# A change to a kernel

A Trainium2 kernel in raw Bass. Each change is traced through the code before it is run; then its result is given, and at the end why.

## The inputs

From the reference program:

~~~python
D_MODEL = 2048
BATCH = 1
SEQ = 512
DEPTH = 1
CHUNK = 64
N_MIXERS = 2
EPS = 1e-6
SSM_EXPAND = 2
D_INNER = SSM_EXPAND * D_MODEL
SSM_HEADDIM = 64
SSM_HEADS = D_INNER // SSM_HEADDIM
SSM_GROUPS = 8
SSM_HEADS_PER_GROUP = SSM_HEADS // SSM_GROUPS
SSM_STATE = 128
SSM_CONV = 4
SSD_CHUNK = CHUNK
CONV_DIM = D_INNER + 2 * SSM_GROUPS * SSM_STATE
SSM_IN = D_INNER + CONV_DIM + SSM_HEADS
DT_MIN = 1e-3
DT_MAX = 1e-1
POOL_EXPAND = 2
D_POOL = POOL_EXPAND * D_MODEL
POOL_WINDOWS = (2, 4, 8, 16)
POOL_GROUPS = len(POOL_WINDOWS)
POOL_GROUP_DIM = D_POOL // POOL_GROUPS
D_MIX = D_MODEL
D_RNN = D_MIX // 2
RNN_BLOCKS = 16
RNN_BLOCK = D_RNN // RNN_BLOCKS
CONV_WIDTH = 4
LRU_C = 8.0
MLA_HEADS = 8
QK_NOPE = 128
QK_ROPE = 64
V_HEAD = 128
D_ATT = MLA_HEADS * V_HEAD
Q_LORA = 512
KV_LORA = 512
ROPE_THETA = 10000.0
Q_BLOCK = 128
IN_SPLITS = (D_RNN, D_RNN, Q_LORA, KV_LORA, QK_ROPE, D_ATT)
D_IN = D_RNN + D_RNN + Q_LORA + KV_LORA + QK_ROPE + D_ATT
ADA_SCALE = 0.5
def setup_inputs(seed=0):
    out = dict(first_inputs(seed))
    for name, value in second_inputs(seed + 1).items():
        if name != "x":
            out[name + "_2"] = value
    return out
def setup_inputs(seed=0):
    import zlib
    import numpy as np
    out = dict(_drawn_inputs(seed))
    spreads = {}
    factors = {'ssm_conv_b': 5.634,
     'b_ada_2': 5.668,
     'conv_b_2': 8.0,
     'b_rg_a_2': 200.0,
     'b_rg_x_2': 64.0,
     'q_a_norm_2': 8.0,
     'w_uq_2': 3.723,
     'kv_a_norm_2': 8.0,
     'q_norm_nope_2': 8.0,
     'q_norm_rope_2': 8.0,
     'k_norm_nope_2': 8.0,
     'k_norm_rope_2': 8.0,
     'w_rg_a_2': 2.772}
    for name, (base, spread) in spreads.items():
        noise = np.random.default_rng([zlib.crc32(name.encode()), seed]).standard_normal(out[name].shape)
        drawn = base * np.exp(spread * noise) if base else spread * noise
        out[name] = __import__('jax').numpy.asarray(drawn.astype(out[name].dtype))
    for name, factor in factors.items():
        out[name] = (out[name] * factor).astype(out[name].dtype)
    return out
~~~

## The kernel

This version passes the check below. Parts that the changes do not touch are left out, as marked.

~~~python
from contextlib import ExitStack
import numpy as np
import concourse.bass as bass
from concourse import mybir
F32 = mybir.dt.float32
F32R = mybir.dt.float32r
I32 = mybir.dt.int32
ALU = mybir.AluOpType
ACT = mybir.ActivationFunctionType
AX_X = mybir.AxisListType.X
P = 128
SEQ = 512
NT = SEQ // P
D = 2048
KB = D // P
EPS = 1e-6
D_INNER = 4096
GROUPS = 8
HPG = 8
HD = 64
HEADS = GROUPS * HPG
STATE = 128
TAPS = 4
CONV_DIM = D_INNER + 2 * GROUPS * STATE
CONV_BLOCKS = CONV_DIM // P
GB = D_INNER // GROUPS // P
Q = P
NQ = SEQ // Q
RING = 4
UKT = 4
UCOL = 256
UNIT = UKT * UCOL
# ... lines 33 to 35 left out
DT_UNITS = KB // UKT
ADA = 3 * D
ADA_COLS = ADA // GROUPS
ROW_CONV_W = (0, 48, 128, 176)
ROW_LN, ROW_QA, ROW_KVA = 96, 112, 116
ROW_NORM = 224
# ... lines 42 to 47 left out
NOPE, ROPE, VH = 128, 64, 128
QH = NOPE + ROPE
PAIRS = ATT_HEADS // 2
LORA_KB = 4
COL_QKV, COL_KR, COL_GA = 2048, 3072, 3136
LRU_C = 8.0
SM_SCALE = float(QH) ** -0.5
SERIES_TO = 0.25
# ... lines 56 to 61 stand in the diff
L_OUT1 = 1 + GROUPS * (GU // RING + 2)
U_RNN = U_OUT1 + OUT_PANELS * OUT1_UPP
RNN_PANELS, QKV_PANELS, GA_PANELS = 8, 4, 4
U_QKV = U_RNN + RNN_PANELS * UPP
U_GA = U_QKV + QKV_PANELS * UPP
U_KR = U_GA + GA_PANELS * UPP
U_PAIR = U_KR + DT_UNITS
U_OUT2 = U_PAIR + PAIRS * 4
U_END = U_OUT2 + OUT_PANELS * OUT2_UPP
def landed_before(unit):
    return L_OUT1 + (unit - U_OUT1) // RING
LRU_STEPS = 18
PAIR_STEPS = 21
# ... lines 75 to 80 stand in the diff
    def done(self, instruction):
        instruction.then_inc(self.sem, 1)
        self.n += 1
    def wait(self, behind=0):
# ... lines 85 to 92 left out
def columns(ap, start, size):
    return ap[:, bass.ds(start, size)]
def build_program(nc, x, ln_g, final_g, ssm_w_in, ssm_conv_w, ssm_conv_b, ssm_dt_bias, ssm_a_log, ssm_d,
# ... lines 96 to 99 left out
    with ctx:
# ... lines 101 to 105 left out
        def sb(name, shape, dt=F32, scope=ctx):
            return scope.enter_context(nc.sbuf_tensor(name, shape, dt))
        cs_rows = nc.dram_tensor("cs_rows", (HEADS, SEQ), F32).ap()
        y_rows = nc.dram_tensor("y_rows", (D_INNER, SEQ), F32).ap()
        x1_rows = nc.dram_tensor("x1_rows", (SEQ, D), F32).ap()
        x1n_rows = nc.dram_tensor("x1n_rows", (SEQ, D), F32).ap()
        ada_part = nc.dram_tensor("ada_part", (P, ADA), F32).ap()
        ps = ctx.enter_context(nc.psum_tensor("ps", [P, 8, 512], F32))
        w_raw = sb("w_raw", [P, RING, UNIT])
# ... lines 115 to 118 left out
        cols = sb("cols", [P, 4 * P])
        ysq = sb("ysq", [P, SEQ])
        small = sb("small", [P, 64])
        yrs, x1ss, x1rs = small[:, 0:4], small[:, 4:8], small[:, 8:12]
# ... lines 123 to 130 stand in the diff
        dcol = sb("dcol", [P, HEADS // 2], F32, scope1)
        convc = sb("convc", [P, TAPS + 1, CONV_BLOCKS], F32, scope1)
        prep = sb("prep", [P, 3 * NT, HEADS], F32, scope1)
        silu_c = sb("silu_c", [P, KB], F32, scope1)
        th_c = sb("th_c", [P, KB], F32, scope1)
# ... lines 136 to 142 left out
        alog_b = sb("alog_b", [P, HEADS], F32, scope_x)
        dtv = [sb(f"dtv{i}", [P, NT, HEADS], F32, scope_x) for i in range(6)]
# ... lines 145 to 153 stand in the diff
        th = sb("th", [P, 2, 2, SEQ], F32, scope_g)
        csb = sb("csb", [P, 2, HPG, Q], F32, scope_g)
        seg = sb("seg", [P, HPG, Q], F32, scope_g)
        xdt = sb("xdt", [P, HPG, HD], F32, scope_g)
        xw = sb("xw", [P, HPG, HD], F32, scope_g)
        ytok = sb("ytok", [P, GB, P], F32, scope_g)
        state = sb("state", [P, HPG, HD], F32, scope_g)
        btok = sb("btok", [P, P], F32, scope_g)
        cbm = sb("cbm", [P, P], F32, scope_g)
        yt = sb("yt", [P, GB, SEQ], F32, scope_g)
        ytmp = sb("ytmp", [P, SEQ], F32, scope_g)
        gprep = sb("gprep", [P, 3 * NT, HPG], F32, scope_g)
        gconv = sb("gconv", [P, TAPS + 1, 6], F32, scope_g)
        gd = sb("gd", [P, GB], F32, scope_g)
        wa = sb("wa", [P, 2 * HPG], F32, scope_g)
        we = sb("we", [P, 2 * HPG], F32, scope_g)
        scope_g.close()
        scope1.close()
        gateb = sb("gateb", [P, D])
# ... lines 173 to 183 stand in the diff
        qkvc = sb("qkvc", [P, 2 * LORA_KB, SEQ], F32, scope2)
        scope_f = ExitStack()
# ... lines 186 to 193 left out
        c_hi = sb("c_hi", [P, 2 * LORA_KB, SEQ], F32R, scope_a)
        c_lo = sb("c_lo", [P, 2 * LORA_KB, SEQ], F32R, scope_a)
        q_tok = sb("q_tok", [P, NT, 2, QH], F32, scope_a)
        kv_tok = sb("kv_tok", [P, NT, 2, NOPE + VH], F32, scope_a)
        sqt = sb("sqt", [P, NT, 2, QH], F32, scope_a)
# ... lines 199 to 216 left out
        y2_hi = sb("y2_hi", [P, KB, SEQ], F32R, scope_z)
        y2_lo = sb("y2_lo", [P, KB, SEQ], F32R, scope_z)
        xo = sb("xo", [P, NT, TCOL], F32, scope_z)
        oo = sb("oo", [P, NT, TCOL], F32, scope_z)
# ... lines 221 to 252 left out
        unit_used = sem("unit_used")
# ... lines 254 to 267 left out
        z_acc_freed = sem("z_acc_freed")
        z_tanh_ready = sem("z_tanh_ready")
        conv_summed = sem("conv_summed")
# ... lines 271 to 284 left out
        yt_free = sem("yt_free")
# ... lines 286 to 289 left out
        ada_stored = sem("ada_stored")
# ... lines 291 to 294 left out
        y_in_landed = [sem(f"y_in_landed{i}") for i in range(2)]
        y_hi_ready = sem("y_hi_ready")
        y_lo_ready = sem("y_lo_ready")
        x_in_landed = sem("x_in_landed")
        d_bank_done = sem("d_bank_done")
        d_bank_freed = sem("d_bank_freed")
        x1_free = sem("x1_free")
# ... lines 302 to 377 left out
        x_tok = x[0].rearrange("(t p) n -> p t n", p=P)
        x1_tok = x1_rows.rearrange("(t p) n -> p t n", p=P)
# ... lines 380 to 387 left out
        def walk(eng, body, steps=None, per=0):
            body(0, False, True)
            with eng.Fori(1, GROUPS) as g:
                if steps:
                    steps.enter(g, per)
                body(g, True, True)
            if steps:
                steps.leave(GROUPS - 1, per)
            body(GROUPS, True, False)
        @block.sync
        def _(sp):
# ... lines 399 to 423 left out
            for u in range(DT_UNITS):
                sp.dma_start(unit_ap(w_raw, u, HEADS), w_in_rows[:, u * UKT:(u + 1) * UKT,
                             D_INNER + CONV_DIM:]).then_inc(raw_landed[u], 16)
            sp.wait_ge(unit_used, DT_UNITS)
            sp.wait_ge(cs_stored, 16)
            def body(g, prev, cur):
                if not cur:
                    return
                for u in range(GU):
# ... lines 433 to 435 left out
                    dst = unit_ap(w_raw, s)
                    src = w_in_rows[:, kq * UKT:(kq + 1) * UKT, :]
                    if p == 0:
                        loads = [(dst[:, :, h * P:(h + 1) * P], src,
                                  g * P + 2 * D_INNER + h * GROUPS * P, P) for h in range(2)]
                    elif p == 3:
                        loads = [(dst[:, k:k + 2, :], src[:, k:k + 2, :], g * GB * P, UCOL) for k in (2, 0)]
                    else:
                        at = (D_INNER if p < 3 else 0) + (p - 1) % 2 * UCOL
                        loads = [(dst, src, g * GB * P + at, UCOL)]
                    wait = sp.snap(g * GU + u + DT_UNITS - RING + 1) if prev else u + DT_UNITS - RING + 1
                    loads = [(to, rows_, sp.snap(at) if prev else at, n) for to, rows_, at, n in loads]
                    sp.wait_ge(lo_ready, wait)
                    for to, rows_, at, n in loads:
                        sp.dma_start(to, rows_[:, :, bass.ds(at, n)]).then_inc(raw_landed[s], 16)
                    if u < KB:
                        ada_at = sp.snap(g * ADA_COLS) if prev else 0
                        used = sp.snap(g * KB + u - 1) if prev else u - 1
                        if u >= 2 or prev:
                            sp.wait_ge(ada_used, used)
                        sp.dma_start(ada_raw[:, u % 2, :],
                                     w_ada_rows[:, u, bass.ds(ada_at, ADA_COLS)]
                                     ).then_inc(ada_landed[u % 2], 16)
            walk(sp, body)
            def load(unit, slot, view, src):
                sp.wait_ge(lo_ready, unit)
                sp.dma_start(view, src).then_inc(raw_landed[slot], 16)
# ... lines 463 to 480 stand in the diff
                for u in range(UPP):
                    n = unit + u - RING + 1
                    load(n if isinstance(n, int) else sp.snap(n), u % RING, unit_ap(w_raw, u % RING),
                         w2_rows[:, u * UKT:(u + 1) * UKT, bass.ds(at, UCOL)])
            load_panel(0, U_RNN, 0)
# ... lines 486 to 491 stand in the diff
            sp.dma_start(fgb[:], final_g.partition_broadcast(P)).then_inc(fgb_landed, 16)
            sp.dma_start(rt_i[:], positions_2[0].rearrange("(t p) -> p t", p=P),
# ... lines 494 to 501 left out
            with sp.Fori(1, RNN_PANELS) as i:
                load_panel(i, i * UPP + U_RNN, i * UCOL)
            with sp.Fori(0, QKV_PANELS) as i:
                load_panel(i, i * UPP + U_QKV, i * UCOL + COL_QKV)
            with sp.Fori(0, GA_PANELS) as i:
                load_panel(i, i * UPP + U_GA, i * UCOL + COL_GA)
            for u in range(DT_UNITS):
                load(U_KR + u - RING + 1, u, unit_ap(w_raw, u, ROPE),
# ... lines 510 to 512 left out
            with sp.Fori(0, PAIRS) as i:
                for u in range(4):
                    cols_, rows_ = (2 * QH, uq_rows) if u < 2 else (TCOL, ukv_rows)
                    n = sp.snap(i * 4 + (U_PAIR + u - RING + 1))
                    at = sp.snap(i * cols_)
                    load(n, u, tok_view(w_raw, u, cols_),
                         rows_[:, u % 2 * TKT:(u % 2 + 1) * TKT, bass.ds(at, cols_)])
            w_rows = w_out_2[0].rearrange("(k p) n -> p k n", p=P)
            def out2_units(i, us):
                fixed = isinstance(i, int)
                at = i * TCOL if fixed else sp.snap(i * TCOL)
                for u in us:
                    n = i * OUT2_UPP + (U_OUT2 + u - RING + 1)
                    load(n if fixed else sp.snap(n), u % RING, tok_view(w_raw, u % RING),
                         w_rows[:, u * TKT:(u + 1) * TKT, bass.ds(at, TCOL)])
            def out2_rest(i):
                fixed = isinstance(i, int)
                at = i * TCOL if fixed else sp.snap(i * TCOL)
                n = i + 1 if fixed else sp.snap(i + 1)
                sp.wait_ge(xo_free, n)
                sp.dma_start(xo[:], x1n_tok[:, :, bass.ds(at, TCOL)]).then_inc(xo_landed, 16)
                out2_units(i, range(RING, OUT2_UPP))
            out2_units(0, range(RING))
            sp.wait_ge(unit_used, U_OUT2)
            sp.wait_ge(head_read, ATT_HEADS)
            sp.sem_inc(xo_free, 1)
# ... lines 539 to 543 left out
        def _(pool):
# ... lines 545 to 561 left out
            pool.sem_inc(consts_made, 1)
# ... lines 563 to 565 left out
            nc.gpsimd.memset(xraw[:], 0.0).then_inc(pads_zeroed, 1)
            def load_cs(g, c):
                src = cs_rows[bass.ds(g * HPG, HPG), c * Q:(c + 1) * Q]
# ... lines 569 to 571 left out
            pool.sem_inc(yt_free, 1)
            def body(g, prev, cur):
                gp = g - 1
                if prev:
# ... lines 576 to 578 left out
                    if cur:
# ... lines 580 to 582 left out
                if cur:
                    pool.wait_ge(ada_used, g * KB + KB)
                    pool.dma_start(columns(ada_part, g * ADA_COLS, ADA_COLS), ada_acc[:]).then_inc(ada_stored, 16)
                if prev:
                    pool.wait_ge(yt_ready, gp * NQ + NQ)
                    pool.wait_ge(z_acc_freed, 2 * g)
                    nc.gpsimd.tensor_tensor(yt[:], yt[:], gz[:], ALU.mult).then_inc(gated, 1)
                    pool.wait_ge(gated, g)
                    pool.dma_start(y_rows[bass.ds(gp * GB * P, GB * P), :].rearrange("(b p) n -> p b n", p=P),
# ... lines 592 to 594 left out
                        st.wait()
                        st.done(nc.gpsimd.tensor_tensor(ysq[:], ysq[:], ytmp[:], ALU.add))
                        st.wait()
# ... lines 598 to 610 stand in the diff
            pool.sem_inc(gates_free, 1)
            with pool.Fori(0, RNN_BLOCKS) as j:
                pool.wait_ge(gates_free, j + 1)
                for kind, w in enumerate((w_rg_a_2, w_rg_x_2)):
                    for h in range(2):
                        pool.dma_start(wblk[h * 64:(h + 1) * 64, kind, h * 64:(h + 1) * 64],
                                       w[0, bass.ds(j * 2 + h, 1), :, :].rearrange("o i j -> (o i) j")
                                       ).then_inc(wblk_landed, 16)
            pool.wait_ge(unit_used, U_PAIR)
# ... lines 620 to 631 left out
            with pool.Fori(0, PAIRS) as g:
# ... lines 633 to 649 left out
                nc.gpsimd.tensor_tensor(qpe[:, :, :, 0:ROPE // 2], rt[0][:], rt[1][:], ALU.subtract)
# ... lines 651 to 654 left out
        def _(act):
# ... lines 656 to 667 left out
            def hi(g, u):
# ... lines 669 to 673 left out
                else:
                    act.wait_ge(raw_landed[s], (g * 7 + 1 + 2 + u // RING + u // (3 * UPP)) * 16)
                    act.wait_ge(unit_used, before - RING + 1)
                    n = UNIT
                nc.scalar.activation(w_hi[:, s, 0:n], w_raw[:, s, 0:n], ACT.Copy).then_inc(hi_ready, 1)
            for u in range(DT_UNITS):
                hi(None, u)
            for kb in range(KB):
                act.wait_ge(x_turned, kb + 1)
                nc.scalar.activation(hn_hi[:, kb, :], ps[:, kb % 8, :], ACT.Copy,
                                     scale=cols[:, ROW_LN + kb:ROW_LN + kb + 1]).then_inc(hn_hi_ready, 1)
            act.wait_ge(dt_abs_ready, 1)
            nc.scalar.activation(dtv[1][:], dtv[1][:], ACT.Exp, scale=-1.0)
# ... lines 687 to 691 left out
            def take_raw(g, j):
                act.wait_ge(unit_used, g * GU + (j + 1) * UPP + DT_UNITS)
                if not isinstance(g, int) or g:
                    act.wait_ge(conv_summed, g * 3)
                b = 2 * (j % 2)
                nc.scalar.activation(xraw[:, 2 * j:2 * j + 2, 3:], ps[:, b:b + 2, :], ACT.Copy
                                     ).then_inc(x_acc_freed, 1)
            def conv_tanh(g, j):
                act.wait_ge(conv_summed, g * 3 + j + 1)
                if j == 0 and (not isinstance(g, int) or g):
                    act.wait_ge(z_acc_freed, g * 2)
# ... lines 703 to 706 left out
            def z_tanh(g, j):
                act.wait_ge(unit_used, g * GU + (4 + j) * UPP + DT_UNITS)
                act.wait_ge(conv_done, g * 3 + 2 + j)
                b = 2 * (1 - j)
                nc.scalar.activation(th[:, 1 - j, :, :], ps[:, b:b + 2, :], ACT.Tanh, scale=0.5
# ... lines 712 to 717 left out
            def body(g, prev, cur):
                gp = g - 1
                for u in range(GU):
                    if cur:
                        hi(g, u)
                    if prev and u == 2:
# ... lines 724 to 756 stand in the diff
                act.wait_ge(x1t_landed[t], 16)
                nc.scalar.activation(xh[:, t, :], x1t[:, t, :], ACT.Square, accum_out=x1ss[:, t:t + 1]
# ... lines 759 to 769 left out
            for kb in range(KB):
                act.wait_ge(h_mod_ready, kb + 1)
                nc.scalar.activation(h_hi[:, kb, :], adab[:, kb % 4 * SEQ:(kb % 4 + 1) * SEQ], ACT.Copy
                                     ).then_inc(h_hi_ready, 1)
            act.wait_ge(lru_abs_ready, 1)
            nc.scalar.activation(le[1][:], le[1][:], ACT.Exp, scale=-1.0).then_inc(lru_exp_ready, 1)
# ... lines 776 to 780 left out
            def panels(part, unit, count, dst, lru=None):
                fb = part * 8
                with act.Fori(0, count) as i:
                    for u in range(UPP):
                        if u == UPP - 1:
                            act.wait_ge(f_bank_done, i + (part * 4 + 1))
                            nc.scalar.activation(dst[:, bass.ds(i * 2, 1), :], ps[:, 0:1, :], ACT.Copy
                                                 ).then_inc(f_bank_freed, 1)
                            act.wait_ge(unit_used, i * UPP + (unit + UPP))
                            nc.scalar.activation(dst[:, bass.ds(i * 2 + 1, 1), :], ps[:, 1:2, :], ACT.Copy
                                                 ).then_inc(f_bank_freed, 1)
                        split_hi(i * UPP + (unit + RING + u), u, i + (landed_before(unit) + 2))
# ... lines 793 to 795 left out
                        if u == 1:
                            act.wait_ge(gates_summed, i + (lru + 1))
                            nc.scalar.activation(lt[1][:], ps[:, 4, :], ACT.Tanh, bias=lc[:, 5:6], scale=0.5)
                            nc.scalar.activation(lt[2][:], ps[:, 5, :], ACT.Tanh, bias=lc[:, 6:7], scale=0.5
                                                 ).then_inc(gates_free, 1)
                            nc.scalar.activation(lt[3][:], gr[:, bass.ds(j, 1), :].rearrange("p o n -> p (o n)"),
                                                 ACT.Tanh, scale=0.5).then_inc(gates_ready, 1)
# ... lines 803 to 815 left out
            act.wait_ge(unit_used, U_PAIR)
# ... lines 817 to 830 left out
            def pair(g, prev, cur):
                gp = g - 1
                for k in range(8):
                    if cur and k in (2, 4):
                        to, n, r = (q_tok, 2 * QH, rsq) if k == 2 else (kv_tok, TCOL, rskv)
                        act.wait_ge(unit_used, g * 4 + (U_PAIR + k))
# ... lines 837 to 865 left out
                if cur:
# ... lines 867 to 870 left out
                    nc.scalar.activation(qpt[:], ps[:, 4, :], ACT.Copy).then_inc(qk_ready, 1)
# ... lines 872 to 876 left out
            act.wait_ge(unit_used, U_OUT2)
            for b in range(KB):
                src = xr[:, b, :] if b < 8 else ga[:, b - 8, :]
                nc.scalar.activation(y2_hi[:, b, :], src, ACT.Copy).then_inc(y2_hi_ready, 1)
            def out2_panel(i, last):
# ... lines 882 to 886 left out
                act.dma_start(out_tok[:, :, bass.ds(i * TCOL, TCOL)], oo[:]).then_inc(out_stored, 16)
# ... lines 888 to 890 left out
            act.wait_ge(out_stored, 16 * (OUT_PANELS + 1))
        @block.vector
        def _(dve):
# ... lines 894 to 903 left out
            nc.vector.tensor_copy(cols[:], ps[:, 7, :]).then_inc(cols_ready, 1)
# ... lines 905 to 921 left out
            def lo(g, u):
# ... lines 923 to 925 left out
                nc.vector.tensor_tensor(w_lo[:, s, 0:n], w_raw[:, s, 0:n], w_hi[:, s, 0:n].bitcast(F32),
                                        ALU.subtract).then_inc(lo_ready, 1)
# ... lines 928 to 930 left out
            dve.wait_ge(unit_used, DT_UNITS)
# ... lines 932 to 973 left out
            def ada_rows(g, k):
                dve.wait_ge(ada_landed[k % 2], (g * (KB // 2) + k // 2 + 1) * 16)
                if k == 0:
                    if not isinstance(g, int) or g:
                        dve.wait_ge(ada_stored, g * 16)
# ... lines 979 to 985 left out
            def conv(g, j):
# ... lines 987 to 992 left out
                for k in (2, 1, 0):
                    for b in range(2):
# ... lines 995 to 998 left out
                        if (k, b) == (0, 1):
                            tap.then_inc(conv_summed, 1)
# ... lines 1001 to 1007 left out
            def z_silu(g, j):
# ... lines 1009 to 1012 left out
                nc.vector.scalar_tensor_tensor(gz[:, 2 * j:2 * j + 2, :], th[:, 1 - j, :, :], 1.0,
                                               ps[:, b:b + 2, :], ALU.add, ALU.mult).then_inc(z_acc_freed, 1)
# ... lines 1015 to 1058 left out
            def chunk_skip(gp, c):
                dve.wait_ge(ytok_turned, gp * NQ + c + 1)
                if c == 0:
                    dve.wait_ge(yt_free, gp + 1)
# ... lines 1063 to 1067 left out
            def body(g, prev, cur):
# ... lines 1069 to 1071 left out
                    st.wait()
                for u in range(GU):
                    if cur:
# ... lines 1075 to 1080 stand in the diff
                        chunk_skip(gp, u // 3 - 2)
                    if prev and u in (3, 6, 9, 12):
# ... lines 1083 to 1088 stand in the diff
                        conv(g, 0)
                    if cur and u == 16:
                        conv(g, 1)
                    if cur and u == 17:
                        conv_silu(g, 0)
                        conv(g, 2)
                    if cur and u == 18:
                        conv_silu(g, 1)
# ... lines 1097 to 1135 stand in the diff
                dve.wait_ge(x1_std_ready, n)
                st.done(nc.vector.reciprocal(x1rs, x1rs))
# ... lines 1138 to 1144 left out
            st.done(nc.vector.tensor_tensor(shc, ps[:, 4, 0:KB], cols[:, ROW_SHIFT_B:ROW_SHIFT_B + KB], ALU.add))
            st.done(nc.vector.scalar_tensor_tensor(scc, ps[:, 5, 0:KB], 1.0, cols[:, ROW_SCALE_B:ROW_SCALE_B + KB],
# ... lines 1147 to 1157 left out
            for kb in range(KB + 1):
# ... lines 1159 to 1163 left out
                if kb:
                    dve.wait_ge(h_hi_ready, kb)
                    at = slice((kb - 1) % 4 * SEQ, ((kb - 1) % 4 + 1) * SEQ)
                    nc.vector.tensor_tensor(h_lo[:, kb - 1, :], adab[:, at], h_hi[:, kb - 1, :].bitcast(F32),
                                            ALU.subtract).then_inc(h_lo_ready, 1)
            dve.sem_inc(f_bank_freed, 2)
            for k in range(TAPS):
                st.done(nc.vector.tensor_copy(lconst[:, k, :], cols[:, ROW_CONV2_W + 8 * k:ROW_CONV2_W + 8 * k + 8]))
            st.done(nc.vector.tensor_copy(lconst[:, 4, :], cols[:, ROW_CONV2_B:ROW_CONV2_B + 8]))
            for k, at in ((5, ROW_RG_A), (6, ROW_RG_X)):
                st.done(nc.vector.tensor_scalar(lconst[:, k, :], cols[:, at:at + 8], 0.5, None, ALU.mult))
            lam = cols[:, ROW_LRU:ROW_LRU + 8]
# ... lines 1176 to 1251 left out
            def lru_logs(gb, n):
# ... lines 1253 to 1271 left out
                nc.vector.tensor_tensor(lt[4][:], lt[4][:], lt[5][:], ALU.subtract).then_inc(var_ready, 1)
# ... lines 1273 to 1291 left out
            dve.wait_ge(unit_used, U_PAIR)
# ... lines 1293 to 1300 left out
            dve.sem_inc(latent_var_ready, 1)
# ... lines 1302 to 1410 left out
            dve.sem_inc(z_bank_freed, NT)
            dve.wait_ge(y2_lo_ready, KB)
            dve.sem_inc(out_stored, 16)
            def out2_panel(i, last):
                for u in range(OUT2_UPP):
                    if u == OUT2_UPP - 1:
                        dve.wait_ge(xo_landed, i * 16 + 16)
                        dve.wait_ge(out_stored, i * 16 + 16)
                        for t in range(NT):
                            if t < NT - 1:
                                dve.wait_ge(z_bank_done, i * (NT - 1) + t + 1)
                            else:
                                dve.wait_ge(unit_used, i * OUT2_UPP + (U_OUT2 + OUT2_UPP))
# ... lines 1424 to 1428 left out
                        dve.sem_inc(xo_free, 1)
# ... lines 1430 to 1435 left out
        def _(pe):
# ... lines 1437 to 1454 left out
            def three(out_, a_hi, a_lo, b_hi, b_lo, start, stop):
                nc.tensor.matmul(out_, a_hi, b_hi, start=start, stop=False)
                nc.tensor.matmul(out_, a_hi, b_lo, start=False, stop=False)
                return nc.tensor.matmul(out_, a_lo, b_hi, start=False, stop=stop)
            for u in range(DT_UNITS):
# ... lines 1460 to 1468 left out
                mm.then_inc(unit_used, 1)
# ... lines 1470 to 1478 left out
            def project(g, u):
                p, kq = divmod(u, UPP)
                s = u % RING
                if kq == 0:
                    if p == 0:
                        if not isinstance(g, int) or g:
                            pe.wait_ge(z_acc_freed, g * 2)
# ... lines 1486 to 1488 left out
                for k in range(UKT):
                    kb = kq * UKT + k
                    for n in range(2):
                        w = [unit_ap(r, s)[:, k, n * P:(n + 1) * P] for r in (w_hi, w_lo)]
                        mm = three(ps[:, 2 * (p % 2) + n, :], *w, hn_hi[:, kb, :], hn_lo[:, kb, :],
                                   kb == 0, kb == KB - 1)
                mm.then_inc(unit_used, 1)
# ... lines 1496 to 1525 left out
            def body(g, prev, cur):
                gp = g - 1
                for u in range(GU):
                    if cur:
                        project(g, u)
                    if prev and u in (1, 4, 7, 10):
                        chunk_turn(gp, u // 3)
                    if prev and u in (3, 6, 9, 12):
# ... lines 1534 to 1542 stand in the diff
                        freed(t)
# ... lines 1544 to 1565 stand in the diff
                    for b in range(KB):
                        mm = nc.tensor.matmul(ps[:, 4 + k, b:b + 1], adab[:, b * P:(b + 1) * P], ones[:, 0:1],
                                              start=True, stop=True)
                else:
                    pe.wait_ge(d_bank_freed, NT * (OUT_PANELS + 1))
# ... lines 1571 to 1584 left out
            def panels(part, unit, count, lru=None):
                with pe.Fori(0, count) as i:
                    for u in range(UPP):
                        pe.wait_ge(lo_ready, i * UPP + (unit + u + 1))
                        for n in range(2):
                            if u == 0:
                                pe.wait_ge(f_bank_freed, i * 2 + (part * 8 + n + 1))
                            for k in range(UKT):
                                kb = u * UKT + k
                                w = [unit_ap(r, u)[:, k, n * P:(n + 1) * P] for r in (w_hi, w_lo)]
                                mm = three(ps[:, n, :], *w, h_hi[:, kb, :], h_lo[:, kb, :],
# ... lines 1596 to 1598 left out
                        mm.then_inc(unit_used, 1)
# ... lines 1600 to 1612 left out
            for u in range(DT_UNITS):
# ... lines 1614 to 1620 left out
                mm.then_inc(unit_used, 1)
# ... lines 1622 to 1633 left out
            pe.sem_inc(pe_turned, 1)
            pe.wait_ge(kpt_ready, 1)
            pe.wait_ge(c_lo_ready, 2 * LORA_KB)
# ... lines 1637 to 1666 left out
            def pair(g, prev, cur):
# ... lines 1668 to 1671 left out
                for k in range(10):
                    if cur and k < 4:
                        half = k % 2
# ... lines 1675 to 1683 stand in the diff
                    if prev and k == 7:
                        head_sum(gp, 0)
                    if prev and k >= 2:
                        turn_prob(gp, k - 2)
                if cur:
# ... lines 1689 to 1697 left out
                if cur:
# ... lines 1699 to 1706 left out
            with pe.Fori(1, PAIRS) as g:
                pair(g, True, True)
            pair(PAIRS, True, False)
# ... lines 1710 to 1716 stand in the diff
        "ssm_norm_g", "ssm_w_out", "c_2", "positions_2", "w_ada_2", "b_ada_2", "w_in_2", "conv_w_2", "conv_b_2",
        "w_rg_a_2", "b_rg_a_2", "w_rg_x_2", "b_rg_x_2", "lru_lambda_2", "q_a_norm_2", "w_uq_2", "kv_a_norm_2",
# ... lines 1719 to 1732 left out
~~~

## The check

Each version is built for the chip and then run in the instruction-level simulator with its race detector on. The run must end, and the outputs must be finite and agree with the reference within bounds. A version can fail by a data race, a semaphore race, a deadlock, NaN or inf, wrong values, a read of memory that it has not written, or a refusal by the build. The simulator fills memory that was never written with NaN and refuses most reads of bytes that still belong to an earlier tile.

## Change 1, to the kernel above

~~~diff
--- before.py
+++ after.py
@@ -56,6 +56,7 @@
 NEG = -1.0e30
 TKT, TCOL = 2, 512
 OUT1_UPP = D_INNER // P // TKT
+Y_HALF = D_INNER // P // 2
 OUT2_UPP = KB // TKT
 OUT_PANELS = D // TCOL
 U_OUT1 = DT_UNITS + GROUPS * GU
@@ -75,6 +76,7 @@
 ROUND = 1.5 * 2 ** 23
 PI32 = 3.1415925
 TURN = (6.28125, 2.0 ** -9 - 2.0 ** -16, 2 * np.pi - 6.28125 - 2.0 ** -9 + 2.0 ** -16)
+LAST_SCAN = (3, 4, 5, 7, 8, 10, 11, 13)
 class Steps:
     def __init__(self, eng, sem):
         self.eng, self.sem, self.n, self.base = eng, sem, 0, 0
@@ -123,8 +125,12 @@
         rsq, rskv, krs = small[:, 12:16], small[:, 16:20], small[:, 20:24]
         shc, scc = small[:, 24:40], small[:, 40:56]
         scope1 = ExitStack()
+        ada_raw = sb("ada_raw", [P, 2, ADA_COLS], F32, scope1)
+        ada_acc = sb("ada_acc", [P, ADA_COLS], F32, scope1)
+        sb("kept_later", [P, 80], F32, scope1)
         hn_hi = sb("hn_hi", [P, KB, SEQ], F32R, scope1)
         hn_lo = sb("hn_lo", [P, KB, SEQ], F32R, scope1)
+        xraw = sb("xraw", [P, 6, 3 + SEQ], F32, scope1)
         tri = sb("tri", [P, P], F32, scope1)
         halves = sb("halves", [2, P], F32, scope1)
         d2 = sb("d_pairs", [2, HEADS // 2], F32, scope1)
@@ -145,9 +151,6 @@
         cs_t = sb("cs_t", [HEADS, SEQ], F32, scope_x)
         scope_x.close()
         scope_g = ExitStack()
-        ada_raw = sb("ada_raw", [P, 2, ADA_COLS], F32, scope_g)
-        ada_acc = sb("ada_acc", [P, ADA_COLS], F32, scope_g)
-        xraw = sb("xraw", [P, 6, 3 + SEQ], F32, scope_g)
         bct = sb("bct", [P, 2, SEQ], F32, scope_g)
         xst = sb("xst", [P, GB, SEQ], F32, scope_g)
         gz = sb("gz", [P, GB, SEQ], F32, scope_g)
@@ -173,11 +176,15 @@
         rope_t = sb("rope_t", [P, 2, NT, ROPE // 2])
         lconst = sb("lconst", [P, 8, RNN_BLOCKS])
         scope_o = ExitStack()
-        y_hi = sb("y_hi", [P, D_INNER // P, SEQ], F32R, scope_o)
-        y_lo = sb("y_lo", [P, D_INNER // P, SEQ], F32R, scope_o)
+        y_parts = [[sb(f"y_{what}{i}", [P, Y_HALF, SEQ], F32R, scope_o) for what in ("hi", "lo")]
+                   for i in range(1)]
         y_in = sb("y_in", [P, 2, 2, SEQ], F32, scope_o)
+        y_parts += [[sb(f"y_{what}{i}", [P, Y_HALF, SEQ], F32R, scope_o) for what in ("hi", "lo")]
+                    for i in range(1, 2)]
         x1p = sb("x1p", [P, NT, TCOL], F32, scope_o)
         scope_o.close()
+        def y_block(b, low):
+            return y_parts[b // Y_HALF][low][:, b % Y_HALF, :]
         scope2 = ExitStack()
         xr = sb("xr", [P, RNN_BLOCKS, SEQ], F32, scope2)
         ga = sb("ga", [P, RNN_BLOCKS, SEQ], F32, scope2)
@@ -463,18 +470,43 @@
             def tok_view(ring, slot, n=TCOL):
                 return ring[:, slot, 0:TKT * n].rearrange("p (k n) -> p k n", k=TKT)
             w_rows = ssm_w_out[0].rearrange("(k p) n -> p k n", p=P)
-            sp.wait_ge(yt_free, GROUPS + 1)
-            sp.sem_inc(x1_free, 16)
-            with sp.Fori(0, OUT_PANELS) as i:
-                at = sp.snap(i * TCOL)
-                for u in range(OUT1_UPP):
-                    n = sp.snap(i * OUT1_UPP + (U_OUT1 + u - RING + 1))
-                    load(n, u % RING, tok_view(w_raw, u % RING),
+            def out1_units(i, us):
+                fixed = isinstance(i, int)
+                at = i * TCOL if fixed else sp.snap(i * TCOL)
+                for u in us:
+                    n = i * OUT1_UPP + (U_OUT1 + u - RING + 1)
+                    load(n if fixed else sp.snap(n), u % RING, tok_view(w_raw, u % RING),
                          w_rows[:, u * TKT:(u + 1) * TKT, bass.ds(at, TCOL)])
-                    if u == OUT1_UPP // 2:
-                        n = sp.snap(i * 16 + 16)
-                        sp.wait_ge(x1_free, n)
-                        sp.dma_start(x1p[:], x_tok[:, :, bass.ds(at, TCOL)]).then_inc(x_in_landed, 16)
+            def load_y(j):
+                if j >= 2:
+                    sp.wait_ge(y_lo_ready, 2 * (j - 1))
+                sp.dma_start(y_in[:, j % 2, :, :], y_rows[j * 2 * P:(j + 1) * 2 * P, :].rearrange(
+                    "(b p) n -> p b n", p=P)).then_inc(y_in_landed[j % 2], 16)
+            def load_x1(i):
+                fixed = isinstance(i, int)
+                at = i * TCOL if fixed else sp.snap(i * TCOL)
+                n = i * 16 + 16
+                sp.wait_ge(x1_free, n if fixed else sp.snap(n))
+                sp.dma_start(x1p[:], x_tok[:, :, bass.ds(at, TCOL)]).then_inc(x_in_landed, 16)
+            out1_units(0, range(RING))
+            sp.wait_ge(conv_summed, 3 * GROUPS)
+            sp.wait_ge(yt_free, GROUPS)
+            for j in range(Y_HALF // 2):
+                load_y(j)
+                if j >= RING:
+                    out1_units(0, (j,))
+            for j in range(Y_HALF // 2, Y_HALF):
+                load_y_wait = j == Y_HALF // 2
+                if load_y_wait:
+                    sp.wait_ge(yt_free, GROUPS + 1)
+                    sp.sem_inc(x1_free, 16)
+                load_y(j)
+                out1_units(0, (j,))
+            load_x1(0)
+            with sp.Fori(1, OUT_PANELS) as i:
+                out1_units(i, range(OUT1_UPP // 2))
+                load_x1(i)
+                out1_units(i, range(OUT1_UPP // 2, OUT1_UPP))
             w2_rows = w_in_2[0].rearrange("(k p) n -> p k n", p=P)
             def load_panel(i, unit, col):
                 at = col if isinstance(col, int) else sp.snap(col)
@@ -486,6 +518,7 @@
             sp.wait_ge(unit_used, U_RNN)
             sp.wait_ge(x1_free, 16 * (OUT_PANELS + 1))
             sp.dma_start(gateb[:], b_ada_2[0, 2 * D:].partition_broadcast(P)).then_inc(gateb_landed, 16)
+            sp.wait_ge(ada_stored, 16 * GROUPS)
             sp.dma_start(adab[:], ada_part[:, 0:D]).then_inc(adab_landed, 16)
             for t in range(NT):
                 sp.dma_start(x1t[:, t, :], x1_rows[t * P:(t + 1) * P, :]).then_inc(x1t_landed[t], 16)
@@ -598,13 +631,6 @@
                     pool.wait_ge(y_stored, g * 16)
                     pool.sem_inc(yt_free, 1)
             walk(pool, body, st, 2 * GB)
-            pool.wait_ge(unit_used, U_OUT1)
-            pool.wait_ge(ada_stored, 16 * GROUPS)
-            for j in range(D_INNER // P // 2):
-                if j >= 2:
-                    pool.wait_ge(y_lo_ready, 2 * (j - 1))
-                pool.dma_start(y_in[:, j % 2, :, :], y_rows[j * 2 * P:(j + 1) * 2 * P, :].rearrange(
-                    "(b p) n -> p b n", p=P)).then_inc(y_in_landed[j % 2], 16)
             pool.wait_ge(h_lo_ready, KB)
             nc.gpsimd.memset(wblk[:], 0.0).then_inc(wblk_zeroed, 1)
             pool.wait_ge(wblk_zeroed, 1)
@@ -724,33 +750,45 @@
                         z_tanh(gp, 1)
                     if prev and u in (3, 6, 9, 12):
                         chunk_exps(gp, u // 3 - 1)
+                    if not cur and u in LAST_SCAN:
+                        j = LAST_SCAN.index(u)
+                        y_hi(j)
+                        out1_hi(0, j)
                     if cur and u in (5, 10, 14):
                         take_raw(g, {5: 0, 10: 1, 14: 2}[u])
                     if cur and u in (16, 17, 18):
                         conv_tanh(g, u - 16)
                     if cur and u == 19:
                         z_tanh(g, 0)
-            walk(act, body)
             def split_hi(unit, slot, landed):
                 act.wait_ge(raw_landed[slot], landed * 16)
                 act.wait_ge(unit_used, unit - RING + 1)
                 nc.scalar.activation(w_hi[:, slot, :], w_raw[:, slot, :], ACT.Copy).then_inc(hi_ready, 1)
+            def out1_hi(i, u):
+                split_hi(i * OUT1_UPP + (U_OUT1 + u), u % RING,
+                         i * (OUT1_UPP // RING) + (landed_before(U_OUT1) + 1 + u // RING))
+            def y_hi(j):
+                for b in (2 * j, 2 * j + 1):
+                    if b % 2 == 0:
+                        act.wait_ge(y_in_landed[j % 2], 16 * (j // 2 + 1))
+                    if b == 0:
+                        act.wait_ge(unit_used, U_OUT1)
+                    nc.scalar.activation(y_block(b, 0), y_in[:, j % 2, b % 2, :], ACT.Copy,
+                                         scale=cols[:, ROW_NORM + b:ROW_NORM + b + 1]).then_inc(y_hi_ready, 1)
+            walk(act, body)
             act.wait_ge(yt_free, GROUPS + 1)
-            act.wait_ge(unit_used, U_OUT1)
+            for j in range(Y_HALF // 2, Y_HALF):
+                y_hi(j)
+                out1_hi(0, j)
             act.wait_ge(ysq_mean_ready, 1)
             nc.scalar.activation(yrs, yrs, ACT.Sqrt).then_inc(ysq_std_ready, 1)
             for u in range(RING):
-                split_hi(U_OUT1 + u, u, landed_before(U_OUT1) + 1)
-            for b in range(D_INNER // P):
-                j = b // 2
-                if b % 2 == 0:
-                    act.wait_ge(y_in_landed[j % 2], 16 * (j // 2 + 1))
-                nc.scalar.activation(y_hi[:, b, :], y_in[:, j % 2, b % 2, :], ACT.Copy,
-                                     scale=cols[:, ROW_NORM + b:ROW_NORM + b + 1]).then_inc(y_hi_ready, 1)
-            with act.Fori(0, OUT_PANELS) as i:
-                for u in range(OUT1_UPP):
-                    split_hi(i * OUT1_UPP + (U_OUT1 + RING + u), u % RING,
-                             i * (OUT1_UPP // RING) + (landed_before(U_OUT1) + 2 + u // RING))
+                out1_hi(1, u)
+            act.wait_ge(d_bank_freed, 2 * NT)
+            act.dma_start(x1_tok[:, :, 0:TCOL], x1p[:]).then_inc(x1_free, 16)
+            with act.Fori(1, OUT_PANELS) as i:
+                for u in range(RING, OUT1_UPP + RING):
+                    out1_hi(i, u)
                 act.wait_ge(d_bank_freed, i * NT + 2 * NT)
                 act.dma_start(x1_tok[:, :, bass.ds(i * TCOL, TCOL)], x1p[:]).then_inc(x1_free, 16)
             for t in range(NT):
@@ -1075,6 +1113,9 @@
                         lo(g, u)
                     if prev and u == 2:
                         z_silu(gp, 1)
+                        if not cur:
+                            dve.wait_ge(z_acc_freed, 2 * GROUPS)
+                            dve.sem_inc(d_bank_freed, NT)
                     if cur and u < KB:
                         ada_rows(g, u)
                     if prev and u in (6, 9, 12, 15):
@@ -1083,6 +1124,9 @@
                         chunk_prepare(gp, u // 3 - 1)
                     if prev and u in (5, 8, 11, 14):
                         chunk_collect(gp, (u - 5) // 3)
+                    if not cur and u in LAST_SCAN:
+                        y_lo(LAST_SCAN.index(u))
+                        out1_lo(0, LAST_SCAN.index(u))
                     if cur and u == 15:
                         conv_constants(g)
                         st.wait()
@@ -1097,39 +1141,48 @@
                     if cur and u == 19:
                         conv_silu(g, 2)
                         z_silu(g, 0)
-            walk(dve, body, st, 46)
             def split_lo(unit, slot):
                 dve.wait_ge(hi_ready, unit + 1)
                 nc.vector.tensor_tensor(w_lo[:, slot, :], w_raw[:, slot, :], w_hi[:, slot, :].bitcast(F32),
                                         ALU.subtract).then_inc(lo_ready, 1)
+            def out1_lo(i, u):
+                split_lo(i * OUT1_UPP + (U_OUT1 + u), u % RING)
+            def y_lo(j):
+                for b in (2 * j, 2 * j + 1):
+                    dve.wait_ge(y_hi_ready, b + 1)
+                    nc.vector.scalar_tensor_tensor(y_block(b, 1), y_in[:, j % 2, b % 2, :],
+                                                   cols[:, ROW_NORM + b:ROW_NORM + b + 1],
+                                                   y_block(b, 0).bitcast(F32), ALU.mult, ALU.subtract
+                                                   ).then_inc(y_lo_ready, 1)
             def mean_eps(out_, in_, n, eps=EPS):
                 return nc.vector.tensor_scalar(out_, in_, 1.0 / n, eps, ALU.mult, ALU.add)
+            walk(dve, body, st, 46)
+            for j in range(Y_HALF // 2, Y_HALF):
+                y_lo(j)
+                out1_lo(0, j)
             dve.wait_ge(ysq_summed, 1)
             mean_eps(yrs, ps[:, 4, 0:NT], D_INNER, 4 * EPS).then_inc(ysq_mean_ready, 1)
             dve.wait_ge(ysq_std_ready, 1)
             nc.vector.reciprocal(yrs, yrs).then_inc(yrs_ready, 1)
             dve.wait_ge(yrs_ready, 1)
-            dve.sem_inc(d_bank_freed, NT)
-            for u in range(RING):
-                split_lo(U_OUT1 + u, u)
-            for b in range(D_INNER // P):
-                dve.wait_ge(y_hi_ready, b + 1)
-                nc.vector.scalar_tensor_tensor(y_lo[:, b, :], y_in[:, b // 2 % 2, b % 2, :],
-                                               cols[:, ROW_NORM + b:ROW_NORM + b + 1],
-                                               y_hi[:, b, :].bitcast(F32), ALU.mult, ALU.subtract
-                                               ).then_inc(y_lo_ready, 1)
-            with dve.Fori(0, OUT_PANELS) as i:
-                for u in range(OUT1_UPP):
-                    if u == OUT1_UPP - 1:
-                        dve.wait_ge(x_in_landed, i * 16 + 16)
-                        for t in range(NT):
-                            if t < NT - 1:
-                                dve.wait_ge(d_bank_done, i * (NT - 1) + t + 1)
-                            else:
-                                dve.wait_ge(unit_used, i * OUT1_UPP + (U_OUT1 + OUT1_UPP))
-                            nc.vector.scalar_tensor_tensor(x1p[:, t, :], ps[:, t, :], yrs[:, t:t + 1], x1p[:, t, :],
-                                                           ALU.mult, ALU.add).then_inc(d_bank_freed, 1)
-                    split_lo(i * OUT1_UPP + (U_OUT1 + RING + u), u % RING)
+            def x1_panel(i):
+                dve.wait_ge(x_in_landed, i * 16 + 16)
+                for t in range(NT):
+                    if t < NT - 1:
+                        dve.wait_ge(d_bank_done, i * (NT - 1) + t + 1)
+                    else:
+                        dve.wait_ge(unit_used, i * OUT1_UPP + (U_OUT1 + OUT1_UPP))
+                    nc.vector.scalar_tensor_tensor(x1p[:, t, :], ps[:, t, :], yrs[:, t:t + 1], x1p[:, t, :],
+                                                   ALU.mult, ALU.add).then_inc(d_bank_freed, 1)
+            for u in range(RING - 1):
+                out1_lo(1, u)
+            x1_panel(0)
+            out1_lo(1, RING - 1)
+            with dve.Fori(1, OUT_PANELS) as i:
+                for u in range(RING, OUT1_UPP + RING):
+                    if u == OUT1_UPP + RING - 1:
+                        x1_panel(i)
+                    out1_lo(i, u)
             def rstd(n):
                 dve.wait_ge(x1_squared, NT * n)
                 mean_eps(x1rs, x1ss, D).then_inc(x1_mean_ready, 1)
@@ -1534,9 +1587,9 @@
                         chunk_sum(gp, u // 3 - 1)
                     if prev and u in (5, 8, 11, 14):
                         chunk_turn_back(gp, (u - 5) // 3)
-            walk(pe, body)
+                    if not cur and u in LAST_SCAN:
+                        out1_unit(0, LAST_SCAN.index(u))
             def tok_unit(unit_wait, slot, n, lhs, kb0, first, last, freed=None, done=None):
-                a_hi, a_lo = lhs
                 pe.wait_ge(lo_ready, unit_wait)
                 for t in range(NT):
                     if first and freed is not None:
@@ -1544,22 +1597,30 @@
                     at = slice(t * P, (t + 1) * P)
                     for k in range(TKT):
                         w = [r[:, slot, k * n:(k + 1) * n] for r in (w_hi, w_lo)]
-                        mm = three(ps[:, t, 0:n], a_hi[:, kb0 + k, at], a_lo[:, kb0 + k, at], *w,
+                        mm = three(ps[:, t, 0:n], *(a(kb0 + k)[:, at] for a in lhs), *w,
                                    first and k == 0, last and k == TKT - 1)
                     if last and done is not None and t < NT - 1:
                         mm.then_inc(done, 1)
                 mm.then_inc(unit_used, 1)
+            def blocks(tensors):
+                return [lambda b, a=a: a[:, b, :] for a in tensors]
+            def out1_unit(i, u):
+                pe.wait_ge(y_lo_ready, (u + 1) * TKT)
+                tok_unit(i * OUT1_UPP + (U_OUT1 + u + 1), u % RING, TCOL,
+                         [lambda b: y_block(b, 0), lambda b: y_block(b, 1)], u * TKT,
+                         u == 0, u == OUT1_UPP - 1,
+                         lambda t: pe.wait_ge(d_bank_freed, i * NT + t + 1), d_bank_done)
+            walk(pe, body)
             pe.wait_ge(yt_free, GROUPS + 1)
             for t in range(NT):
                 mm = nc.tensor.matmul(ps[:, 4, t:t + 1], ysq[:, t * P:(t + 1) * P], ones[:, 0:1],
                                       start=True, stop=True)
             mm.then_inc(ysq_summed, 1)
-            with pe.Fori(0, OUT_PANELS) as i:
+            for u in range(Y_HALF // TKT, OUT1_UPP):
+                out1_unit(0, u)
+            with pe.Fori(1, OUT_PANELS) as i:
                 for u in range(OUT1_UPP):
-                    pe.wait_ge(y_lo_ready, (u + 1) * TKT)
-                    tok_unit(i * OUT1_UPP + (U_OUT1 + u + 1), u % RING, TCOL, (y_hi, y_lo), u * TKT,
-                             u == 0, u == OUT1_UPP - 1,
-                             lambda t: pe.wait_ge(d_bank_freed, i * NT + t + 1), d_bank_done)
+                    out1_unit(i, u)
             for k in range(3):
                 pe.wait_ge(adab_landed, 16 * (k + 1))
                 if k < 2:
@@ -1675,9 +1736,9 @@
                         if k == 2:
                             pe.wait_ge(q_read, g + 1)
                         if k < 2:
-                            tok_unit(g * 4 + (U_PAIR + k + 1), k, 2 * QH, (c_hi, c_lo), half * TKT, half == 0, half == 1)
+                            tok_unit(g * 4 + (U_PAIR + k + 1), k, 2 * QH, blocks((c_hi, c_lo)), half * TKT, half == 0, half == 1)
                         else:
-                            tok_unit(g * 4 + (U_PAIR + k + 1), k, TCOL, (c_hi, c_lo), LORA_KB + half * TKT,
+                            tok_unit(g * 4 + (U_PAIR + k + 1), k, TCOL, blocks((c_hi, c_lo)), LORA_KB + half * TKT,
                                      half == 0, half == 1)
                     if prev and k < 8:
                         score(gp, k)
@@ -1710,7 +1771,7 @@
             with pe.Fori(0, OUT_PANELS) as i:
                 for u in range(OUT2_UPP):
                     pe.wait_ge(y2_lo_ready, (u + 1) * TKT)
-                    tok_unit(i * OUT2_UPP + (U_OUT2 + u + 1), u % RING, TCOL, (y2_hi, y2_lo), u * TKT,
+                    tok_unit(i * OUT2_UPP + (U_OUT2 + u + 1), u % RING, TCOL, blocks((y2_hi, y2_lo)), u * TKT,
                              u == 0, u == OUT2_UPP - 1,
                              lambda t: pe.wait_ge(z_bank_freed, i * NT + t + 1), z_bank_done)
 _INS = ["x", "ln_g", "final_g", "ssm_w_in", "ssm_conv_w", "ssm_conv_b", "ssm_dt_bias", "ssm_a_log", "ssm_d",
~~~

### Trace

1. Hunks, in order.
 - Constants: adds `Y_HALF` = 4096/128/2 = 16 and `LAST_SCAN`, eight values of u.
 - SBUF: `ada_raw`, `ada_acc` and `xraw` move from `scope_g` to `scope1`; a filler `kept_later` stands before `hn_hi`. `y_hi`/`y_lo` split into halves, with `y_in` between them.
 - Sync: out1 panel 0 is peeled, y loads come here from pool, `ada_stored` is waited after the `gateb` DMA.
 - Pool: the waits on `unit_used` and `ada_stored` and the y loads go.
 - Scalar, vector, tensor: panel 0 units 0..7 run inside the last body; `d_bank_freed` gets its first NT there.
 - Tensor: `tok_unit` takes accessors; its other callers use `blocks`.

2. Sync schedule in numbers. `out1_units(0, range(RING))` waits `lo_ready` at U_OUT1-3 .. U_OUT1. Then come `conv_summed` >= 24 and `yt_free` >= 8, then `load_y(0)` and `load_y(1)` with no further wait, and `load_y(j)` for j >= 2 after `y_lo_ready` 2(j-1). Units 4..15 wait `lo_ready` U_OUT1+1 .. U_OUT1+12. The slot landing counts are `landed_before(U_OUT1) + 1 + u // RING`, so +1 for units 0..3 and +4 for 12..15; panel 1 starts at +5. These agree with one load per slot per four units.

3. Can the last body deadlock? At u = 3 scalar does `y_hi(0)` (needs `y_in_landed` 16 and `unit_used` U_OUT1), then `out1_hi(0,0)`. Vector does `y_lo(0)` and `out1_lo(0,0)`; tensor does `out1_unit(0,0)` after `y_lo_ready` 2, `lo_ready` U_OUT1+1 and `d_bank_freed` 1..4. Those four come from the vector engine at u = 2. Middle: unit 4 at u = 8 has scalar waiting `unit_used` U_OUT1+1, which tensor gives at its u = 3. Last: unit 7 at u = 13 waits U_OUT1+4, given at tensor u = 7. `yt_free` 8 is the initial 1 plus groups 0..6, the last given by pool in body 7, which needs none of the new loads. No cycle appears in the printed lines; the chunk helpers' bodies are left out.

4. PSUM banks. Panel 0 writes banks 0..3 early. The z accumulators also lie there; `dve.wait_ge(z_acc_freed, 2 * GROUPS)` precedes `dve.sem_inc(d_bank_freed, NT)`, so their last read by `z_silu(7,1)` has completed. The sum of squares uses bank 4. `x1_panel(i)` reads bank t after `d_bank_done` 3i+t+1, or after `unit_used` for the last bank. These close.

5. DRAM. `load_y(0..7)` reads rows 0..2047, that is groups 0..3; `yt_free` 8 follows `y_stored` for groups 0..6. Rows of the second half wait `yt_free` 9. Closed by those two waits.

6. SBUF layout, in bytes per partition from the start of `scope1`.
 - `ada_raw` 2*768*4 = 6144: [0, 6144). `ada_acc` 3072: [6144, 9216). `kept_later` 320: [9216, 9536). `hn_hi` 32768: [9536, 42304). `hn_lo`: [42304, 75072). `xraw` 6*515*4 = 12360: [75072, 87432).
 - After `scope1.close()`: `gateb` 8192: [0, 8192). `rope_t` 2*4*32*4 = 1024: [8192, 9216). `lconst` 8*RNN_BLOCKS*4. RNN_BLOCKS is in left-out lines, but `lconst[:, k, :]` receives eight columns of `cols`, and the gate loop indexes blocks `j * 2 + h` of 16, so it is 8: 256 bytes, [9216, 9472).
 - Hence `y_hi0` [9472, 42240), `y_lo0` [42240, 75008), `y_in` [75008, 83200), `y_hi1` from 83200.
 This assumes that closed scopes return their bytes and the next tensor takes them in order, which is what the overlays are built on.

7. Is each early write of these ranges ordered after the old owner? `y_hi0` and `y_lo0` lie over `hn_hi`/`hn_lo`; `if b == 0: act.wait_ge(unit_used, U_OUT1)` covers them. `y_in` lies over `xraw`, whose last reader is `conv(7,2)`; `conv_summed` 24 covers that. But `y_in` starts at 75008, 64 bytes before `xraw`: those are `hn_lo[:, 15, 496:512]`. Who reads them last? `project(7,19)`, with kq = 3 and kb = 12..15, uses `hn_lo[:, kb, :]` as moving operand and signals only by `mm.then_inc(unit_used, 1)`. Does sync wait `unit_used` U_OUT1 before `load_y(0)`? No: only `lo_ready` U_OUT1, which vector raises before tensor begins that unit, `conv_summed` 24 from vector u = 17, and `yt_free` 8, which concerns group 6. So the DMA into `y_in[:, 0]` is not ordered after those matmuls. By the byte sums this is a write racing a read.

8. `gateb` over `ada_raw` and `ada_acc`. `gateb` [0, 8192) covers bytes 6144..8191 of `ada_acc`, which group 7's `pool.dma_start(columns(ada_part, ...), ada_acc[:]).then_inc(ada_stored, 16)` reads. Sync issues `sp.dma_start(gateb[:], ...)` after `unit_used` U_RNN and `x1_free`, and only in the next line `sp.wait_ge(ada_stored, 16 * GROUPS)`. Is completion implied elsewhere? `ada_rows(7,0)` waits 112, not 128. Pool's old `pool.wait_ge(ada_stored, 16 * GROUPS)`, which preceded the y loads, is removed. `y_stored` 128 belongs to a later DMA of the same pool queue, and the Trainium skill's DMA page says two DMAs through one engine are not ordered and that the completion semaphore is the ordering available. The read of `ada_acc` is thus unordered with the `gateb` write by the printed lines. In time it lies far apart, but a detector that follows semaphores has no edge to use. Before the change `ada_acc` lay in `scope_g`, elsewhere than `gateb`, and the removed wait stood in the chain.

9. Remaining places. `y_hi1`/`y_lo1` lie over `xraw`'s tail, `tri` and later tensors; scalar writes `y_hi1` after `yt_free` 9, and vector writes `y_lo1` after `y_hi_ready`. `y_in` reuse: `y_lo_ready` 2(j-1) means both blocks of pair j-2 were read by vector, and scalar's reads precede through `y_hi_ready`. `x1p`: `load_x1(0)` follows `x1_free` 16, later panels the store's 16. `yrs` is read by `x1_panel(0)` after `yrs_ready`. Operand kinds are unchanged: f32r operands for the matmuls, fp32 SBUF elsewhere. Under `scope_g` the growth of 320 bytes needs no sum.

10. Weighing. Waits and counts hold, so the program should run rather than hang. Two overlays lack an edge: the first `y_in` load against `hn_lo`'s last 64 bytes, met first and close in time, and `gateb` against the last `ada_acc` store, unordered although far apart. The first rests on the byte layout, the second on a wait placed one line too late. Both are data races; the forecast is that the race detector refuses this version.

Verdict before the run: it fails with a data race (chance of passing: 14 in 100).

### Result

The version failed with a data race.

~~~text
RaceCondition: Single-core race (core 0)
READ(hn_lo) without proper synchronization with prior op WRITE(y_in) that updates y_in_landed0 to 16, but this READ only waited on y_in_landed0 >= 0. The prior op is SDMA packets on HWDGE queue of SP (qSPDynamicHW) engines 0,1,2,3,4,5,6,7,8,9,10,11,12,13,14,15 (#383 on engine 0).
Prior Instruction I-511 :  SP DMACopy wait:S[yt_free]>=8 out=[dt.float32@y_in_set:[[2048, 128], [512, 2], [1, 512]]] in=[dt.float32@y_rows_set:[[512, 128], [65536, 2], [1, 512]]] queue=qSPDynamicHW mode=Copy oob_is_err=True cce_op=AluOpType.bypass single_packet=False ant_dge_precooked=True  update:S[y_in_landed0]+=16
Current Instruction I-5972 :  PE Matmult out=[dt.float32@ps_set:[[4096, 128], [1, 512]]] in=[dt.float32r@hn_lo_set+7680:[[8192, 128], [1, 512]], dt.float32r@w_hi_set+3840:[[4096, 128], [1, 128]]] start_tensor_calc=False stop_tensor_calc=False tile_size=(128, 128) tile_position=(0, 0) 
~~~

## Trying a fix

Step 7 found this fault. The message's WRITE(y_in) by SP after yt_free >= 8 is `load_y(0)`; its READ(hn_lo) at +7680 is block 15 of the last `project`. A repair must order both loads after those matmuls, so sync waits for U_OUT1. Step 8's misplaced `ada_stored` wait is mended too.

~~~diff
--- before.py
+++ after.py
@@ -490,4 +490,5 @@
                 sp.dma_start(x1p[:], x_tok[:, :, bass.ds(at, TCOL)]).then_inc(x_in_landed, 16)
             out1_units(0, range(RING))
+            sp.wait_ge(unit_used, U_OUT1)
             sp.wait_ge(conv_summed, 3 * GROUPS)
             sp.wait_ge(yt_free, GROUPS)
@@ -518,6 +519,6 @@
             sp.wait_ge(unit_used, U_RNN)
             sp.wait_ge(x1_free, 16 * (OUT_PANELS + 1))
+            sp.wait_ge(ada_stored, 16 * GROUPS)
             sp.dma_start(gateb[:], b_ada_2[0, 2 * D:].partition_broadcast(P)).then_inc(gateb_landed, 16)
-            sp.wait_ge(ada_stored, 16 * GROUPS)
             sp.dma_start(adab[:], ada_part[:, 0:D]).then_inc(adab_landed, 16)
             for t in range(NT):
~~~

The last matmul of `project(7, 19)` raises `unit_used` to U_OUT1, so both first loads of `y_in` follow every read of `hn_lo`. No cycle arises: sync has already issued all units those matmuls need. The `gateb` load now follows the last read of `ada_acc`. No byte or count changes. The risk is a further overlay, such as `rope_t` over `ada_acc`, whose writer stands in left-out lines; it likely follows a later sync load. Chance of passing: 82 in 100.

The patched version passed the check.

The run confirms that the wait on `unit_used` orders `load_y(0)`; the patched version was not run on a chip. The cause's "must order both loads" is false: `load_y(1)` fills `y_in` from byte 79104, past `hn_lo`. The patch cures the race: in this layout `load_y(0)` needs that wait, and `load_y(1)` is held by it only because it comes later in sync's program. The `ada_stored` move was not tested alone and mends no fault (see below). The forecast's word on the writer of `rope_t` is a guess at left-out lines.

## Why change 1 failed

The deciding rule is the checker's: two accesses to the same bytes, one of them a write, need an order, and a count that the vector engine raises before the matmuls run gives none. Before the change, pool's `pool.wait_ge(unit_used, U_OUT1)` stood before these loads. A chip would be exposed too: the architecture page of the Trainium skill calls unsynced concurrent access a real hazard.

The trace in hindsight. The forecast of a data race was right. Step 7, on step 6's byte sums, decided it. Step 6 inferred RNN_BLOCKS = 8 from printed uses; the failing run agrees with it.

Step 8 is false in "unordered with the `gateb` write". Within one queue of one engine a later packet's write comes after an earlier packet's read. The `ada_acc` access is a read, and the group 7 y store follows it on pool's queue. Both span 128 partitions and all 16 engines. Pool waits `y_stored` 128 before it raises `yt_free` to 9, and sync waits for that before `gateb`. Step 8's "has no edge to use" is false for the same reason. Step 10's "Two overlays lack an edge" should be one, its "Both are data races" holds for the first alone, and its "a wait placed one line too late" is not a fault. The patched version moved that wait, so its pass does not test the point.

To carry over. When scopes are reused and loads move to another engine, add up both layouts in bytes and test every old tensor under the new one, even at a 64-byte edge, against the order that the moved load actually has, through waits or through a queue.
